# A change to a kernel

A Trainium2 kernel in raw Bass. Each change is traced through the code before it is run; then its result is given, and at the end why.

## The inputs

From the reference program:

~~~python
D_MODEL = 2048
BATCH = 1
SEQ = 128
DEPTH = 2
DEC_BATCH = 1
DEC_SEQ = 256
PAST_LEN = 128
GRID_W = 64
EXPAND = 2
E_MIX = EXPAND * D_MODEL
E_A = E_MIX // 2
E_B = E_MIX - E_A
HEAD_DIM = 128
N_HEADS_A = E_A // HEAD_DIM
NA_ROWS = 8
NA_COLS = 16
NA_QB = 16
NA_KS = NA_QB + NA_COLS
SHORT_CONV = 3
E_C = E_MIX
CONF_CONV = 31
N_EVEN = (DEPTH + 1) // 2
N_ODD = DEPTH // 2
ALPHA = (2.0 * DEPTH) ** 0.25
BETA = (8.0 * DEPTH) ** -0.25
LN_EPS = 1e-5
NEG_BIG = -1e30
kernel_name = "hybrid_natten_shortconv_conformer_dit_step"
_drawn_inputs = setup_inputs
def setup_inputs(seed: int = 0) -> dict:
    key = jax.random.key(seed)
    ks = jax.random.split(key, 24)
    f32 = jnp.float32
    nrm = lambda k, s: jax.random.normal(k, s, f32)
    return {
        "x_prompt": nrm(ks[0], (BATCH, SEQ, D_MODEL)),
        "x_sample": nrm(ks[1], (DEC_BATCH, DEC_SEQ, D_MODEL)),
        "cache_k": nrm(ks[2], (DEC_BATCH, N_EVEN, PAST_LEN, N_HEADS_A, HEAD_DIM)),
        "cache_v": nrm(ks[3], (DEC_BATCH, N_EVEN, PAST_LEN, N_HEADS_A, HEAD_DIM)),
        "c": nrm(ks[4], (DEC_BATCH, D_MODEL)),
        "c_ctx": nrm(ks[5], (D_MODEL,)),
        "w_ada": nrm(ks[6], (DEPTH, D_MODEL, 3 * D_MODEL)) * D_MODEL ** -0.5,
        "b_ada": nrm(ks[7], (DEPTH, 3 * D_MODEL)) * 0.01,
        "ln_g": 1.0 + 0.01 * nrm(ks[8], (DEPTH, D_MODEL)),
        "ln_b": 0.01 * nrm(ks[9], (DEPTH, D_MODEL)),
        "w_in_even": nrm(ks[10], (N_EVEN, D_MODEL, 4 * E_A + 4 * E_B)) * D_MODEL ** -0.5,
        "conv_short_w": nrm(ks[11], (N_EVEN, SHORT_CONV, E_B)) * SHORT_CONV ** -0.5,
        "rpb": 0.02 * nrm(ks[12], (N_EVEN, N_HEADS_A, 2 * NA_ROWS - 1, 2 * NA_COLS - 1)),
        "w_out_even": nrm(ks[13], (N_EVEN, E_MIX, D_MODEL)) * (E_MIX ** -0.5) * BETA,
        "w_in_odd": nrm(ks[14], (N_ODD, D_MODEL, 3 * E_C)) * D_MODEL ** -0.5,
        "conv_conf_w": nrm(ks[15], (N_ODD, CONF_CONV, E_C)) * CONF_CONV ** -0.5,
        "conv_conf_b": 0.01 * nrm(ks[16], (N_ODD, E_C)),
        "ln_conf_g": 1.0 + 0.01 * nrm(ks[17], (N_ODD, E_C)),
        "ln_conf_b": 0.01 * nrm(ks[18], (N_ODD, E_C)),
        "w_out_odd": nrm(ks[19], (N_ODD, E_C, D_MODEL)) * (E_C ** -0.5) * BETA,
    }
def setup_inputs(seed=0):
    import zlib
    import numpy as np
    out = dict(_drawn_inputs(seed))
    spreads = {}
    factors = {'cache_k': 4.48,
     'cache_v': 4.059,
     'b_ada': 5.251,
     'ln_g': 12.908,
     'ln_b': 12.911,
     'rpb': 200.0,
     'conv_conf_b': 23.292,
     'ln_conf_g': 200.0,
     'ln_conf_b': 200.0}
    for name, (base, spread) in spreads.items():
        noise = np.random.default_rng([zlib.crc32(name.encode()), seed]).standard_normal(out[name].shape)
        drawn = base * np.exp(spread * noise) if base else spread * noise
        out[name] = __import__('jax').numpy.asarray(drawn.astype(out[name].dtype))
    for name, factor in factors.items():
        out[name] = (out[name] * factor).astype(out[name].dtype)
    return out
~~~

## The kernel

This version passes the check below. Parts that the changes do not touch are left out, as marked.

~~~python
from contextlib import ExitStack
import concourse.bass as bass
from concourse import mybir
ALU = mybir.AluOpType
ACT = mybir.ActivationFunctionType
AX_X = mybir.AxisListType.X
F32 = mybir.dt.float32
F32R = mybir.dt.float32r
ds = bass.ds
P = 128
D = 2048
KD = D // P
TC, TL = 128, 256
T = TC + TL
E_MIX = 4096
KE = E_MIX // P
HEADS = 16
GRID_W = 64
# ... lines 19 to 22 left out
RPB_R, RPB_C = 2 * NA_ROWS - 1, 2 * NA_COLS - 1
# ... lines 24 to 28 left out
SLAB_K = 8
# ... lines 30 to 40 left out
        self.bodies, self.order = bodies, order
# ... lines 42 to 44 left out
        self.nraw, self.nw, self.na = len(order), len(self.weights), len(self.maps)
# ... lines 46 to 75 left out
CHUNK = 4 * P
# ... lines 77 to 85 left out
for _n, _pair in enumerate(PAIRS):
# ... lines 87 to 103 left out
for _c in range(1, KE):
# ... lines 105 to 109 left out
while _gate < KE - 4:
# ... lines 111 to 113 left out
ODD = Phase(OUT0, 1, _order)
ODD_STRIP = {name: s for s, name in enumerate(ODD_STRIPS)}
ODD_LAST = [ODD.weights.index((s, 1)) for s in range(ODD.nstrips)]
PAIRS_ODD = ODD.nw // 2
NORM_FROM = ODD_TAIL // 2 + 5
NORM = {NORM_FROM + n: range(4 * n, 4 * n + 4) for n in range(KE // 4)}
SPLIT = {PAIRS_ODD - 2 + n: range(4 * n, 4 * n + 4) for n in range(KE // 4)}
def odd_ready(n):
    return [(s, name) for s, name in enumerate(ODD_STRIPS) if ODD_LAST[s] in (2 * n - 2, 2 * n - 1)]
# ... lines 123 to 125 left out
ADDED = {}
for _t in range(KD):
    _body, _pair = (1, 3 + _t) if _t < 4 else (_t // 4 + 1, 1 + _t % 4) if _t < KD - 4 else (3, 6 + (_t > KD - 4))
    ADDED.setdefault((_body, _pair), []).append(_t)
POOLED = KD - 2
# ... lines 131 to 139 stand in the diff
    def enter(self, i, per):
        self.base += self.k
        self.i, self.per, self.k = i, per, 0
    def leave(self, bodies):
        assert self.k == self.per, (self.k, self.per)
        self.base += self.per * bodies
# ... lines 146 to 149 left out
def program(nc, xT, w_ada, w_in_even, w_out_even, w_in_odd, w_out_odd, params, conf_w, rpb,
            cache_k, cache_v, mask, ident, yT, new_k, new_v):
    ctx = ExitStack()
    with ctx:
        sb = lambda name, shape, dt=F32: nc.alloc_sbuf_tensor(name, [P] + shape, dt)
        sem = lambda name: ctx.enter_context(nc.semaphore(name))
# ... lines 156 to 161 left out
        at, _ = arena("input_or_high", KE * T * 4)
        h_hi = placed("h_hi", [KD, T], F32R, at)
        h_lo = placed("h_lo", [KD, T], F32R, at + KD * T * 4)
        o_hi = placed("o_hi", [KE, T], F32R, at)
        at, _ = arena("mixed", KE * T * 4)
        o = placed("o", [KE, T], F32, at)
        o_lo = placed("o_lo", [KE, T], F32R, at)
        maps = [placed(f"map{m}", [2, CHUNK], F32, at + m * 8 * CHUNK) for m in range(MAP_RING)]
        raw = [sb(f"raw{s}", [SLAB_K, P]) for s in range(RING)]
        raw_flat = [r[:].rearrange("p t n -> p (t n)") for r in raw]
        w_hi = [sb(f"w_hi{s}", [SLAB_K, P], F32R) for s in range(RING)]
        w_lo = [sb(f"w_lo{s}", [SLAB_K, P], F32R) for s in range(RING)]
# ... lines 174 to 176 left out
        mod_next = sb("mod_next", [2, KD, 2])
        eyes = sb("eye", [P + 2])
        eye, pick = eyes[:, 0:P], eyes[:, P:P + 2]
        ones = sb("ones", [P])
        at, _ = arena("blocks", 4 * T * 4)
        full = [placed(f"full{e}", [T], F32, at + e * T * 4) for e in range(2)]
        pivot = placed("pivot", [T], F32, at + 2 * T * 4)
# ... lines 184 to 186 left out
        rstd = placed("rstd", [T], F32, at + T * 4)
        square = [placed(f"square{e}", [T], F32, at + (2 + e) * T * 4) for e in range(2)]
# ... lines 189 to 212 left out
        cw = scratch("cw", [KE, TAPS])
# ... lines 214 to 217 left out
        lg = [scratch(f"lg{e}", [T]) for e in range(4)]
        at = base
        rows = scratch("rows", [2, CHUNK])
        bank = [nc.alloc_psum_tensor(f"bank{b}", [P, 512], F32) for b in range(8)]
        STRIP = bank[0:4]
# ... lines 223 to 228 stand in the diff
            .rearrange("h r (q c) -> h q r c", q=GRID_W)[:, :, :, 0:GRID_W]
        def par_of(name):
            a, b = PARAMS[name]
            return par[:, a:b]
        raw_landed = [sem(f"raw_landed{s}") for s in range(RING)]
        slots_found = sem("slots_found")
        map_landed = [sem(f"map_landed{m}") for m in range(MAP_RING)]
        map_used = sem("map_used")
        hi_ready = sem("hi_ready")
        lo_ready = [sem("lo_ready_even"), sem("lo_ready_odd")]
        slab_used = sem("slab_used")
        ada_used = sem("ada_used")
        bank_free = [sem(f"bank_free{s}") for s in range(RING)]
        x_landed = [sem(f"x_landed{j}") for j in range(GROUPS)]
        eye_landed, params_landed = sem("eye_landed"), sem("params_landed")
        cond_cleared = sem("cond_cleared")
        conf_w_landed = sem("conf_w_landed")
        cond_ready = sem("cond_ready")
        rows_out, turned, mod_ready = sem("rows_out"), sem("turned"), sem("mod_ready")
        gates_stored, gates_landed = [sem(f"gates_stored{e}") for e in range(2)], [sem(f"gates_landed{e}") for e in range(4)]
        consts_ready = sem("consts_ready")
        dve_step = sem("dve_step")
        full_ready, top_ready = sem("full_ready"), sem("top_ready")
        h_ready = sem("h_ready")
        part_turned, part_summed = sem("part_turned"), sem("part_summed")
        att_T, att_S, att_PT, att_O = (sem(n) for n in ("att_T", "att_S", "att_PT", "att_O"))
        vk_ready, max_ready, exp_ready, recip_ready, p_ready, pt_ready = (
            sem(n) for n in ("vk_ready", "max_ready", "exp_ready", "recip_ready", "p_ready", "pt_ready"))
        head_done = sem("head_done")
        skewed, bias_landed, cache_landed, bias_ready = (
            sem(n) for n in ("skewed", "bias_landed", "cache_landed", "bias_ready"))
# ... lines 260 to 266 stand in the diff
            sem(n) for n in ("u_ready", "pivot_ready", "pivot_applied", "energy_ready"))
        mean_taken, mean_known, context_ready = sem("mean_taken"), sem("mean_known"), sem("context_ready")
        inv_var_ready, rstd_ready = sem("inv_var_ready"), sem("rstd_ready")
        un_ready, us_ready, mixed_ready = (sem(n) for n in ("un_ready", "us_ready", "mixed_ready"))
        def evicted(eng, ph, i, s):
            b, value = ph.bank(i, s)
            eng.wait_ge(bank_free[b], value + 1)
        def low_half(eng, ph, i, k):
            slot, _ = ph.raw(i, "w", k)
            mine = ph.w(0, k) % RING
            eng.wait_ge(hi_ready, ph.w(i, k) + 1)
            eng.tensor_tensor(w_lo[mine][:], raw[slot][:], w_hi[mine][:].bitcast(F32), ALU.subtract)\
               .then_inc(lo_ready[k % 2], 1)
        block = ctx.enter_context(nc.Block())
        @block.sync
        def _(sp):
# ... lines 283 to 287 left out
            def load(ph, i, r, src):
# ... lines 289 to 296 left out
                sp.dma_start(raw_flat[slot], src).then_inc(raw_landed[slot], 16)
# ... lines 298 to 342 left out
        def _(pe):
# ... lines 344 to 346 left out
            def slab(ph, i, k, hi, lo, blocks_ready=None, t0=0, t1=SLAB_K):
                s, q = ph.weights[k]
                b, value = ph.bank(i, s)
                out = STRIP[b][:, 0:T]
                slot = ph.w(0, k) % RING
                odd, ready = ph.low(i, k)
                if t0 == 0:
                    if q == 0:
                        pe.wait_ge(bank_free[b], value)
                    pe.wait_ge(lo_ready[odd], ready)
                for t in range(t0, t1):
                    kk = q * SLAB_K + t
                    last = q == ph.parts - 1 and t == SLAB_K - 1
                    if blocks_ready:
                        pe.wait_ge(blocks_ready[0], blocks_ready[1] + kk + 1)
                    pe.matmul(out, w_hi[slot][:, t, :], hi[:, kk, :], start=(kk == 0), stop=False)
                    pe.matmul(out, w_hi[slot][:, t, :], lo[:, kk, :], start=False, stop=False)
                    mm = pe.matmul(out, w_lo[slot][:, t, :], hi[:, kk, :], start=False, stop=last)
                if t1 == SLAB_K:
                    mm.then_inc(slab_used, 1)
            def map_slots(j, a, q):
# ... lines 368 to 372 left out
                for g in range(4):
                    kk, n = 2 * q + g, first + g // 2
                    mm = pe.matmul(bank[B_S1 + a][32 * g:32 * g + 32, 0:CHUNK], cond[:, kk, :],
                                   maps[n % MAP_RING][:, g % 2, :], start=(q == 0), stop=(q == PARTS - 2))
                    if g % 2:
                        mm.then_inc(map_used, 1)
            def turn_rows(j, a):
                pe.wait_ge(rows_out, 2 * j + a + 1)
                pe.wait_ge(mod_ready, j + 1)
                for b in range(4):
                    n = 2 * (4 * a + b)
                    mm = pe.matmul(bank[B_S0][:, n:n + 2], rows[:, a, b * P:(b + 1) * P], pick, start=True, stop=True)
                mm.then_inc(turned, 1)
# ... lines 386 to 403 left out
            pe.wait_ge(h_ready, KD)
            pe.sem_inc(head_done, 1)
            def even_head(i, first):
                def strip(s):
                    k = EVEN.weights.index((s, 0))
                    slab(EVEN, i, k, h_hi, h_lo)
                    slab(EVEN, i, k + 1, h_hi, h_lo)
                for k in range(IN_START if first else 0, 8):
                    slab(EVEN, i, k, h_hi, h_lo)
# ... lines 413 to 416 left out
                for j in range(3):
                    ins = pe.transpose(bank[B_V][:, j * P:(j + 1) * P], vT[:, j * P:(j + 1) * P], eye)
                ins.then_inc(att_T, 1)
                slab(EVEN, i, 2 * XIN_, h_hi, h_lo)
                pe.wait_ge(ada_used, EVEN.a(i, PARTS - 1) + 1 + RING)
                for n in range(8):
                    ins = pe.transpose(bank[B_S0 + n // 4][:, n % 4 * P:(n % 4 + 1) * P],
                                       part[:, n % 2, n // 2 * P:(n // 2 + 1) * P], eye)
                ins.then_inc(part_turned, 1)
                slab(EVEN, i, 2 * XIN_ + 1, h_hi, h_lo)
# ... lines 427 to 429 left out
                for qt, b in ((0, B_S0), (1, B_S1)):
                    q_tile = qT[:, TC + qt * P:TC + (qt + 1) * P]
                    pe.matmul(bank[b][:, 0:TL], q_tile, kT[:, TC:T], start=True, stop=True)
                    pe.matmul(bank[b][:, TL:TL + P], q_tile, kcT[:], start=True, stop=True)
                pe.matmul(bank[B_MISC][:, 0:P], qT[:, 0:TC], kT[:, 0:TC], start=True, stop=True).then_inc(att_S, 1)
                strip(BG_)
                slab(EVEN, i, 2 * GB_, h_hi, h_lo)
                pe.wait_ge(p_ready, i + 1)
                for j in range(3):
                    for qt in range(2):
                        n = 2 * j + qt
                        pe.transpose(bank[B_S0 + n // 4][:, n % 4 * P:(n % 4 + 1) * P],
                                     prob[:, qt * 3 * P + j * P:qt * 3 * P + (j + 1) * P], eye)
                pe.transpose(bank[B_S1][:, 2 * P:3 * P], prob[:, 6 * P:7 * P], eye).then_inc(att_PT, 1)
                slab(EVEN, i, 2 * GB_ + 1, h_hi, h_lo)
                pe.wait_ge(pt_ready, 2 * i + 2)
                pe.wait_ge(vk_ready, i + 1)
                pe.matmul(bank[B_V][:, 0:TC], vk[:, 0, :], probT[:, 6, :], start=True, stop=True)
                for j, v in enumerate((vk[:, 1, :], vk[:, 2, :], cv[:])):
                    mm = pe.matmul(bank[B_V][:, TC:T], v, probT[:, 2 * j:2 * j + 2, :].rearrange("p a b -> p (a b)"),
                                   start=(j == 0), stop=(j == 2))
                mm.then_inc(att_O, 1)
            even_head(0, True)
            with pe.Fori(1, EVEN.bodies) as i:
                even_head(i, False)
            def pivot_sum(tile):
# ... lines 456 to 480 stand in the diff
            for k, t in RAMP:
                ahead(k, t)
            for k in range(6, ODD.nw):
                slab(ODD, 0, k, h_hi, h_lo)
                if k == 12:
# ... lines 486 to 492 stand in the diff
            act.sem_inc(slab_used, RING)
            def split_high(ph, i, pair):
                for k in (2 * pair, 2 * pair + 1):
                    high_half(ph, i, k)
            def high_half(ph, i, k):
# ... lines 498 to 501 left out
                act.activation(w_hi[mine][:], raw[slot][:], ACT.Copy).then_inc(hi_ready, 1)
# ... lines 503 to 509 left out
            for t in range(KD):
                act.wait_ge(full_ready, t + 1)
                act.activation(h_hi[:, t, :], full[t % 2][:], ACT.Copy).then_inc(top_ready, 1)
# ... lines 513 to 517 left out
            def even_head(i, first):
# ... lines 519 to 525 left out
                strip_out(V_, vT[:], ACT.Copy)
                act.wait_ge(kt_free, i + 1)
                strip_out(K_, kT[:], ACT.Copy)
                split_high(EVEN, i, 4)
                strip_out(Q_, qT[:], ACT.Copy)
                strip_out(GA_, o[:, ds(i, 1), :], ACT.Silu)
                split_high(EVEN, i, 5)
                strip_out(CG_, o[:, ds(i + HEADS, 1), :], ACT.Copy)
                act.wait_ge(att_T, i + 1)
                act.wait_ge(kt_free, i + 1)
                act.activation(vk[:].rearrange("p a b -> p (a b)"), bank[B_V][:, 0:3 * P], ACT.Copy).then_inc(vk_ready, 1)
# ... lines 537 to 539 left out
                for n, (a, b) in enumerate(((0, 3), (3, 6), (6, 7))):
# ... lines 541 to 544 left out
                for n, (a, b) in enumerate(((0, 3), (3, 6), (6, 7))):
                    p = prob[:, a * P:b * P]
                    ins = act.activation(p, p, ACT.Copy, scale=stat[:, 3, n:n + 1])
# ... lines 548 to 550 left out
                act.activation(probT[:, 0:4, :].rearrange("p a b -> p (a b)"), bank[B_S0][:], ACT.Copy)\
                   .then_inc(pt_ready, 1)
                act.activation(probT[:, 4:7, :], bank[B_S1][:, 0:3 * P].rearrange("p (a b) -> p a b", a=3),
                               ACT.Copy).then_inc(pt_ready, 1)
                strip_out(GB_, sgb[:], ACT.Silu)
            even_head(0, True)
            with act.Fori(1, EVEN.bodies) as i:
                even_head(i, False)
            def out_projection(ph, layer):
                def advance(n):
                    k = n - 2
                    if 0 <= k < KE:
# ... lines 563 to 565 left out
                        act.activation(o_hi[:, k, :], o[:, k, :], ACT.Copy).then_inc(osplit_top, 1)
                def body(i, first, last):
                    for pair in range(8):
                        if first and layer and not pair:
                            for s, (_, c) in odd_ready(PAIRS_ODD):
                                gate_out(s, c)
                        if not (last and pair == 7):
                            split_high(ph, i, pair + 1)
                        if first and layer:
                            odd_step(PAIRS_ODD + pair)
                        elif first:
                            for n in STEPS_OF.get(pair, ()):
                                advance(n)
                        for t in ADDED.get((i, pair), ()):
                            square_of(2 * layer, t, x, z_ready, KD * layer)
                for n in () if layer else STEPS_OF[-1]:
                    advance(n)
                for i in range(ph.bodies):
                    body(i, i == 0, bool(layer) and i == ph.bodies - 1)
            def square_of(call, t, src, ready, count):
                act.wait_ge(ready, count + t + 1)
                if BEFORE[call] + t >= 2:
                    act.wait_ge(square_used, BEFORE[call] + t - 1)
                act.activation(square[t % 2][:], src[:, t, :], ACT.Square).then_inc(squared, 1)
            def root(call, to):
                act.wait_ge(inv_var_ready, call + 1)
                act.activation(to, rstd[:], ACT.Sqrt).then_inc(rstd_ready, 1)
            def affine(layer, t):
                g, b = (par_of(n)[:, layer * KD + t:layer * KD + t + 1] for n in ("ln_g", "ln_b"))
                act.activation(x[:, t, :], x[:, t, :], ACT.Identity, bias=b, scale=g).then_inc(x_ready, 1)
            out_projection(OUT0, 0)
            split_high(ODD, 0, 1)
            act.activation(cond[:, 0, 0:1], ones[:, 0:1], ACT.Sqrt)
            root(0, bank[B_S0][:, 0:T])
            for t in range(KD):
# ... lines 601 to 611 stand in the diff
                act.sem_inc(gates_stored[e], 16)
            def gate_out(s, c):
                act.wait_ge(slab_used, ODD.used(0, s))
                act.wait_ge(gates_stored[c % 2], 16 * (c // 2 + 1))
                b, _ = ODD.bank(0, s)
# ... lines 617 to 630 left out
            def odd_step(n):
                for k in SPLIT.get(n, ()):
                    act.wait_ge(mixed_ready, k + 1)
                    if k == 0:
                        act.wait_ge(slab_used, ODD.w(0, ODD.nw - 5) + 1 + RING)
                    if k == KD // 2:
                        act.wait_ge(slab_used, OUT1.w0 + RING)
                    act.activation(o_hi[:, k, :], o[:, k, :], ACT.Copy).then_inc(osplit_top, 1)
                for k in NORM.get(n, ()):
                    g, b = (par_of(name)[:, k:k + 1] for name in ("conf_g", "conf_lb"))
                    act.wait_ge(un_ready, k + 1)
                    act.activation(o[:, k, :], o[:, k, :], ACT.Silu, bias=b, scale=g).then_inc(us_ready, 1)
                    if 4 <= k + 2 < KE:
                        gate_in(k + 2)
            for n in range(PAIRS_ODD):
# ... lines 646 to 654 left out
                for s, (kind, c) in odd_ready(n):
                    if kind == "b" and c == 3:
                        act.wait_ge(pivot_applied, 1)
                        square_of(1, 0, o, u_ready, 0)
                        square_of(1, 1, o, u_ready, 0)
                    elif kind == "b" and c > 3:
                        square_of(1, c - 2, o, u_ready, 0)
                if n == ODD_TAIL // 2 + 2:
                    square_of(1, KE - 2, o, u_ready, 0)
                if n == ODD_TAIL // 2 + 3:
                    square_of(1, KE - 1, o, u_ready, 0)
                if n == NORM_FROM - 1:
                    for k in range(4):
                        gate_in(k)
                    root(1, rstd_bank)
                odd_step(n)
# ... lines 671 to 682 stand in the diff
            steps = Steps()
            def step(ins):
                ins.then_inc(dve_step, 1)
                dve.wait_ge(dve_step, steps.passed())
            def alternate(ins, chains=2, starts=False):
# ... lines 688 to 691 left out
            def split_low(ph, i, pair):
                low_half(dve, ph, i, 2 * pair)
            def modulate(layer, t):
                if t >= 2:
                    dve.wait_ge(h_ready, layer * KD + t - 1)
                for c, (a, b) in enumerate(((0, TC), (TC, T))):
                    ins = dve.tensor_scalar(full[t % 2][:, a:b], x[:, t, a:b],
                                            mod[:, 3 * layer + 1, t, c:c + 1], mod[:, 3 * layer, t, c:c + 1],
                                            ALU.mult, ALU.add)
                ins.then_inc(full_ready, 1)
            def input_low(layer, t):
                dve.wait_ge(top_ready, layer * KD + t + 1)
# ... lines 704 to 710 stand in the diff
                bb = par_of("b_ada")[:, a * KD:b * KD].rearrange("p (s t c) -> p s t c", t=KD, c=1)\
                    .to_broadcast([P, b - a, KD, 2])
                for s in range(a, b):
                    bs = par_of("b_ada")[:, s * KD:(s + 1) * KD].rearrange("p (t c) -> p t c", c=1)\
                        .to_broadcast([P, KD, 2])
                    step(dve.tensor_tensor(mod[:, s, :, :], mod[:, s, :, :], bs, ALU.add))
                for s in range(a, b):
                    if s % 3 == 1:
                        step(dve.tensor_scalar(mod[:, s, :, :], mod[:, s, :, :], 1.0, None, ALU.add))
            dve.memset(ones[:], 1.0).then_inc(consts_ready, 1)
            dve.wait_ge(params_landed, 16)
            def row_out(j, a):
# ... lines 723 to 725 left out
                dve.tensor_copy(rows[:, a, :], bank[B_S1 + a][:, 0:CHUNK]).then_inc(rows_out, 1)
            def finish(j):
                dve.wait_ge(turned, 2 * j + 2)
                for a in range(2):
                    bb = par_of("b_ada")[:, a * KD + 4 * j:a * KD + 4 * j + 4].rearrange("p (t c) -> p t c", c=1)\
                        .to_broadcast([P, 4, 2])
                    got = bank[B_S0][:, 8 * a:8 * a + 8].rearrange("p (t c) -> p t c", c=2)
                    ins = dve.scalar_tensor_tensor(mod[:, a, 4 * j:4 * j + 4, :], got, float(a), bb, ALU.add, ALU.add)
# ... lines 734 to 736 left out
                for t in range(4 * j, 4 * j + 4):
                    modulate(0, t)
                    if t > 4 * j:
                        input_low(0, t - 1)
                input_low(0, 4 * j + 3)
            step(dve.memset(cx[:], 0.0))
            mod_flat = mod[:].rearrange("p s t c -> p (s t c)")
            def even_head(i, first):
                left = list(range(EVEN.na))
                def map_ahead():
# ... lines 747 to 749 left out
                    for t in range(2):
                        for c in range(2):
                            w, by = raw_flat[slot][:, t * CHUNK:(t + 1) * CHUNK], cond[:, 2 * k + t, c:c + 1]
                            to = part[:, c, :]
                            if k == t == 0:
                                ins = dve.tensor_scalar(to, w, by, None, ALU.mult)
                            else:
                                ins = dve.scalar_tensor_tensor(to, w, by, to, ALU.mult, ALU.add)
# ... lines 758 to 801 left out
                ins = dve.tensor_tensor(cx[:, 2 + TC:2 + T], STRIP[XIN_ % RING][:, TC:T], mix[:, TC:T], ALU.mult)
# ... lines 803 to 805 left out
                for tap in range(3):
                    wt = par_of("short_w")[:, ds(i + tap * KD, 1)]
                    for a, b, z in ((0, TC, 0), (TC, T, 1)):
                        src, dst = cx[:, a + z + tap:b + z + tap], mix[:, a:b]
                        if tap == 0:
                            ins = dve.tensor_scalar(dst, src, wt, None, ALU.mult)
                        else:
                            ins = dve.scalar_tensor_tensor(dst, src, wt, dst, ALU.mult, ALU.add)
# ... lines 814 to 824 left out
                dve.tensor_scalar(stat[:, 0, :], stat[:, 2, :], -1.0, None, ALU.mult).then_inc(max_ready, 1)
# ... lines 826 to 828 left out
                ins = dve.tensor_tensor(mix, mix, STRIP[BG_ % RING][:, 0:T], ALU.mult)
# ... lines 830 to 837 left out
                dve.tensor_tensor(head, head, bank[B_V][:, 0:T], ALU.mult).then_inc(head_done, 1)
# ... lines 839 to 845 left out
            def split_mixed(layer, k):
                dve.wait_ge(osplit_top, layer * KE + k + 1)
                dve.tensor_tensor(o_lo[:, k, :], o[:, k, :], o_hi[:, k, :].bitcast(F32), ALU.subtract)\
                   .then_inc(osplit_ready, 1)
            def odd_step(n):
                def scale(k):
                    dve.wait_ge(mean_taken, k + 1)
                    dve.tensor_tensor(o[:, k, :], o[:, k, :], rstd_bank, ALU.mult).then_inc(un_ready, 1)
                for k in NORM.get(n, ()):
                    dve.tensor_tensor(o[:, k, :], o[:, k, :], mean_bank, ALU.subtract).then_inc(mean_taken, 1)
# ... lines 856 to 861 left out
            def out_projection(ph, layer):
# ... lines 863 to 866 left out
                def body(i, first, last):
                    for pair in range(8):
                        if not (last and pair == 7):
                            split_low(ph, i, pair + 1)
                        if first and layer:
                            odd_step(PAIRS_ODD + pair)
                        elif first:
                            for n in STEPS_OF.get(pair, ()):
                                advance(n)
                        if i == 0 and pair == 5:
                            for t in range(4):
                                if layer:
                                    dve.wait_ge(x_ready, t + 1)
                                dve.tensor_scalar(x[:, t, :], x[:, t, :], ALPHA, None, ALU.mult).then_inc(x_scaled, 1)
                            if not layer:
                                next_modulation()
                        if i == 1 and pair == 2:
                            dve.wait_ge(pivot_ready, 2 * layer + 1)
                            step(dve.tensor_scalar(bank[B_S0][:, 0:T], bank[B_S1][:, 0:T], 1.0 / P, None, ALU.mult))
                            for t in range(4):
                                dve.wait_ge(z_added, 4 * layer + t + 1)
                                dve.tensor_tensor(x[:, t, :], x[:, t, :], bank[B_S0][:, 0:T], ALU.subtract)\
                                   .then_inc(z_ready, 1)
                        if i == 1 and pair in (3, 4, 5):
                            for t in range(4 * pair - 8, 4 * pair - 4):
                                if layer:
                                    dve.wait_ge(x_ready, t + 1)
                                dve.scalar_tensor_tensor(x[:, t, :], x[:, t, :], ALPHA, bank[B_S0][:, 0:T],
                                                         ALU.mult, ALU.subtract).then_inc(x_scaled, 1)
                        for s in {6: (0, 1), 7: (2, 3)}.get(pair, ()):
# ... lines 897 to 899 left out
                            for c, (a, b) in reversed(tuple(enumerate(((0, TC), (TC, T))))):
                                g = mod[:, 3 * layer + 2, t, c:c + 1]
                                ins = dve.scalar_tensor_tensor(x[:, t, a:b], STRIP[s][:, a:b], g, x[:, t, a:b],
                                                               ALU.mult, ALU.add)
# ... lines 904 to 906 left out
                            else:
                                ins.then_inc(z_ready, 1)
                                dve.wait_ge(z_ready, KD * layer + t + 1)
# ... lines 910 to 912 left out
                for i in range(ph.bodies):
                    body(i, i == 0, bool(layer) and i == ph.bodies - 1)
            def next_modulation():
                g, b = (par_of(n)[:, 0:KD].rearrange("p (t c) -> p t c", c=1).to_broadcast([P, KD, 2])
                        for n in ("ln_g", "ln_b"))
                step(dve.tensor_tensor(mod_next[:, 0, :, :], mod[:, 4, :, :], g, ALU.mult))
                step(dve.tensor_tensor(mod_next[:, 1, :, :], mod[:, 4, :, :], b, ALU.mult))
                step(dve.tensor_tensor(mod_next[:, 1, :, :], mod_next[:, 1, :, :], mod[:, 3, :, :], ALU.add))
            def moments(call, width, mean=None):
# ... lines 922 to 935 stand in the diff
                for t in range(2):
                    center(t)
                dve.wait_ge(rstd_ready, 1)
                for t in range(KD):
                    if t < 2:
                        dve.wait_ge(centered, t + 1)
                    else:
                        dve.wait_ge(pool_centered, t - 1)
                    scale(t)
# ... lines 945 to 951 stand in the diff
                    if t == 12:
                        odd, ready = ODD.low(0, 2)
# ... lines 954 to 977 stand in the diff
                wt = cw[:, ds(c, 1), tap:tap + 1].rearrange("p a b -> p (a b)")
                a = acc[tap % 2]
                if tap == 0:
                    ins = dve.tensor_scalar(a, src, wt, par_of("conf_b")[:, ds(c, 1)], ALU.mult, ALU.add)
                elif tap == 1:
                    for a0, b0, z in ((0, TC, 0), (TC, T, HALO)):
                        ins = dve.scalar_tensor_tensor(a[:, a0 + z:b0 + z], src[:, a0 + z:b0 + z], wt, pivot[:, a0:b0],
                                                       ALU.mult, ALU.subtract)
                elif tap < TAPS - 1:
                    ins = dve.scalar_tensor_tensor(a, src, wt, a, ALU.mult, ALU.add)
# ... lines 988 to 991 left out
                for a0, b0, z in ((0, TC, 0), (TC, T, HALO)):
                    ins = dve.scalar_tensor_tensor(to[:, a0:b0], src[:, a0 + z:b0 + z], wt, a[:, a0 + z:b0 + z],
                                                   ALU.mult, ALU.add)
                step(ins)
                for a0, b0, z in ((0, TC, 0), (TC, T, HALO)):
                    ins = dve.tensor_tensor(to[:, a0:b0], to[:, a0:b0], acc[1][:, a0 + z:b0 + z], ALU.add)
                ins.then_inc(u_ready, 1)
                dve.wait_ge(u_ready, c + 1)
            def product(c):
# ... lines 1001 to 1005 left out
                dve.tensor_tensor(u[:, HALO:HALO + TC], STRIP[b][:, 0:TC], sig[c % 2][:, 0:TC], ALU.mult)
                dve.tensor_tensor(u[:, 2 * HALO + TC:2 * HALO + T], STRIP[b][:, TC:T], sig[c % 2][:, TC:T], ALU.mult)\
# ... lines 1008 to 1010 left out
            for c in range(KE):
                for tap in range(TAPS):
                    conv_tap(c % 2, c, tap)
                if c == 1:
                    dve.wait_ge(pivot_ready, 2)
                    step(dve.tensor_scalar(pivot[:], bank[B_S1][:, 0:T], 1.0 / P, None, ALU.mult))
                    for t in range(2):
                        ins = dve.tensor_tensor(o[:, t, :], o[:, t, :], pivot[:], ALU.subtract)
                    ins.then_inc(pivot_applied, 1)
                if c < KE - 1:
                    product(c + 1)
            moments(1, E_MIX, mean_bank)
            dve.wait_ge(rstd_ready, 2)
            odd, ready = ODD.low(0, 2 * NORM_FROM)
            dve.wait_ge(lo_ready[odd], ready)
            for n in range(NORM_FROM, PAIRS_ODD):
                split_low(ODD, 0, n + 1)
# ... lines 1028 to 1034 stand in the diff
            pool.sem_inc(kt_free, 1)
            def skew_of(first, last, dr0, dr1):
                at = first * RPB_R * RPB_C + (dr0 + NA_ROWS - ROWS) * RPB_C + NA_COLS - GRID_W
                src = bass.AP(rpb.tensor, at, [[RPB_R * RPB_C, last - first], [RPB_C, dr1 - dr0], [0, GRID_W],
                                               [1, SKEW_W - 1]])
                pool.dma_start(skew[first:last, dr0:dr1, :, 0:SKEW_W - 1], src).then_inc(skewed, 16)
            pool.wait_ge(h_ready, KD // 4)
# ... lines 1042 to 1045 left out
            def bias_of(i):
# ... lines 1047 to 1054 left out
                pool.tensor_tensor(bias[:], bias[:], msk[:], ALU.add).then_inc(bias_ready, 1)
            def context_out(i):
# ... lines 1057 to 1059 left out
                pool.dma_start(new_k[ds(i, 1)].rearrange("a d t -> (a d) t"), kT[:, 0:TC]).then_inc(kv_stored, 16)
# ... lines 1061 to 1064 left out
            pool.wait_ge(h_ready, KD)
# ... lines 1066 to 1074 left out
            def add_with_square(call, t, src, ready, count):
                pool.wait_ge(ready, count + t + 1)
                pool.wait_ge(total_ready, CLEARED[call] + t)
                pool.tensor_tensor(total[:], total[:], src[:, t, :], ALU.add).then_inc(total_ready, 1)
                pool.wait_ge(squared, BEFORE[call] + t + 1)
                pool.wait_ge(energy_ready, CLEARED[call] + t)
                pool.tensor_tensor(energy[:], energy[:], square[t % 2][:], ALU.add).then_inc(energy_ready, 1)
                pool.wait_ge(energy_ready, CLEARED[call] + t + 1)
                pool.sem_inc(square_used, 1)
            def clear_sums(call, width):
                if call:
                    pool.wait_ge(mean_done, call)
                    pool.wait_ge(square_used, BEFORE[call])
                pool.memset(total[:], 0.0).then_inc(total_ready, 1)
                pool.memset(energy[:], LN_EPS * width / P).then_inc(energy_ready, 1)
            def odd_step(n):
                for k in NORM.get(n, ()):
                    pool.wait_ge(gates_landed[k % 4], 16 * (k // 4 + 1))
                    pool.wait_ge(us_ready, k + 1)
                    pool.tensor_tensor(o[:, k, :], o[:, k, :], lg[k % 4][:], ALU.mult).then_inc(mixed_ready, 1)
# ... lines 1095 to 1107 stand in the diff
                for i in range(ph.bodies):
                    body(i, i == 0, bool(layer) and i == ph.bodies - 1)
            out_projection(OUT0, 0)
            pool.dma_start(cw[:], conf_w).then_inc(conf_w_landed, 16)
            odd, ready = ODD.low(0, 0)
            pool.wait_ge(lo_ready[odd], ready)
            low_half(pool, ODD, 0, 2)
            pool.wait_ge(mean_known, 1)
            for t in range(2, KD):
                pool.tensor_tensor(x[:, t, :], x[:, t, :], pivot[:], ALU.subtract).then_inc(pool_centered, 1)
                if t == KD - 5:
                    low_half(pool, ODD, 0, 3)
            low_half(pool, ODD, 0, 5)
            clear_sums(1, E_MIX)
            odd, ready = ODD.low(0, 4)
            pool.wait_ge(lo_ready[odd], ready)
            for n in range(2, PAIRS_ODD):
                if n < NORM_FROM:
                    low_half(pool, ODD, 0, 2 * n + 2)
                low_half(pool, ODD, 0, 2 * n + 3)
                for s, (kind, c) in odd_ready(n):
                    if kind == "b" and c == 3:
                        pool.wait_ge(pivot_applied, 1)
                        add_with_square(1, 0, o, u_ready, 0)
                        add_with_square(1, 1, o, u_ready, 0)
                    elif kind == "b" and c > 3:
# ... lines 1134 to 1145 stand in the diff
_beside = [(j, a, q) for j in (2, 3) for a in range(2) for q in range(0, PARTS, 2)][4:]
WITH_MAPS = {at: [divmod(n, SLAB_K) for n in range(3 * m, min(3 * m + 3, 4 * SLAB_K))] for m, at in enumerate(_beside)}
_INS = ["xT", "w_ada", "w_in_even", "w_out_even", "w_in_odd", "w_out_odd", "params", "conf_w", "rpb",
        "cache_k", "cache_v", "mask", "ident"]
_OUTS = [("yT", (P, KD, T)), ("new_k", (HEADS, P, TC)), ("new_v", (1, 1, TC, HEADS, P))]
def kernel(**inputs):
# ... lines 1152 to 1157 left out
    def slabs(w):
        k, n = w.shape
        return w.reshape(k // (SLAB_K * P), SLAB_K, P, n // P, P).transpose(3, 0, 2, 1, 4)\
            .reshape(n // P, k // (SLAB_K * P), P, SLAB_K * P)
# ... lines 1162 to 1171 left out
    a["conf_w"] = a["conv_conf_w"][0].reshape(TAPS, KE, P).transpose(2, 1, 0)
# ... lines 1173 to 1190 left out
    y = r["out_yT_dram"].transpose(2, 1, 0).reshape(T, D)
    return (y[None, 0:TC], y[None, TC:T], r["out_new_k_dram"].transpose(2, 0, 1)[None, None], r["out_new_v_dram"])
~~~

## The check

Each version is built for the chip and then run in the instruction-level simulator with its race detector on. The run must end, and the outputs must be finite and agree with the reference within bounds. A version can fail by a data race, a semaphore race, a deadlock, NaN or inf, wrong values, a read of memory that it has not written, or a refusal by the build. The simulator fills memory that was never written with NaN and refuses most reads of bytes that still belong to an earlier tile. The race detector takes semaphore waits and drains, with what follows from them, as order. Queue order serves between TensorE's matmuls and transposes, except in the row-tile case below; on another engine it does not order a compute instruction's write after an earlier compute instruction's read, whatever the distance. It also counts as data races, when nothing orders them, two engines on one PSUM bank and 32-partition quadrant, reads included; two matmuls from different row tiles of one tiling mode into one bank and quadrant; and two Pool instructions in which different Q7 cores both read or both write the same 16 partitions, the cores being counted from each operand's start partition. A wait on an engine's compute instruction covers its earlier compute instructions. Most reads of SBUF or PSUM bytes last written under another tensor's name are refused, padding included.

## Change 1, to the kernel above

~~~diff
--- before.py
+++ after.py
@@ -131,9 +131,9 @@
 CALLS = (POOLED, KE - 2, POOLED)
 BEFORE = (0, KD, KD + KE)
 CLEARED = (1, 2 + POOLED, 3 + POOLED + KE - 2)
-BY_POOL = (2, 5, 8, 11, 14)
-BY_DVE = tuple(t for t in range(KD) if t not in BY_POOL)
-LAST_ORDER = (0, 2, 1, 3, 5, 4, 6, 8, 7, 9, 11, 10, 12, 14, 13, 15)
+CENTERED_BY_DVE = (0, 2, 4, 6, 8, 10)
+CENTERED_BY_POOL = tuple(t for t in range(KD) if t not in CENTERED_BY_DVE)
+LAST_ORDER = (0, 1, 2, 3, 4, 5, 6, 7, 8, 9, 10, 11, 12, 13, 14, 15)
 class Steps:
     def __init__(self):
         self.base, self.k, self.i, self.per = 0, 0, 0, 0
@@ -223,6 +223,7 @@
         B_V, B_S0, B_S1, B_MISC = 4, 5, 6, 7
         acc = [bank[b][:, 0:PADW - 2 * HALO] for b in (B_V, B_MISC)]
         mean_bank, rstd_bank = bank[B_V][:, 0:T], bank[B_MISC][:, 0:T]
+        made = [bank[b][:, 0:T] for b in (B_V, B_MISC)]
         skew = nc.dram_tensor("skew", (HEADS, N_DR, GRID_W, SKEW_W), F32, kind="Internal").ap()
         gates = nc.dram_tensor("gates", (KE, P, T), F32, kind="Internal").ap()
         window = skew.rearrange("h r q c -> h r (q c)")[:, :, GRID_W - 1:GRID_W - 1 + GRID_W * (SKEW_W - 1)]\
@@ -260,7 +261,7 @@
         kv_stored, kt_free, y_stored = sem("kv_stored"), sem("kt_free"), sem("y_stored")
         osplit_top, osplit_ready = sem("osplit_top"), sem("osplit_ready")
         z_added, z_ready, x_scaled, total_ready = (sem(n) for n in ("z_added", "z_ready", "x_scaled", "total_ready"))
-        pool_centered, pool_scaled = sem("pool_centered"), sem("pool_scaled")
+        pool_centered = sem("pool_centered")
         mean_done, centered, squared, square_used, scaled, x_ready = (
             sem(n) for n in ("mean_done", "centered", "squared", "square_used", "scaled", "x_ready"))
         u_ready, pivot_ready, pivot_applied, energy_ready = (
@@ -456,25 +457,30 @@
                 pe.matmul(bank[B_S1][:, 0:T], ones[:], tile, start=True, stop=True).then_inc(pivot_ready, 1)
             def out_projection(ph, layer):
                 for i in range(ph.bodies):
-                    for k in range(ph.nw):
+                    for k in range(ph.nw if i < ph.bodies - 1 else ph.nw - 1):
                         slab(ph, i, k, o_hi, o_lo, (osplit_ready, KE * layer) if i == 0 and k % 4 == 0 else None)
                         if i == 1 and k == 2:
                             pe.wait_ge(z_added, 4 * layer + 1)
                             pivot_sum(x[:, 0, :])
-                stats(2 * layer, x, KD, z_ready, KD * layer)
-            def stats(call, src, blocks, ready, count):
+                slab(ph, ph.bodies - 1, ph.nw - 1, o_hi, o_lo, None, 0, SLAB_K // 2)
+                gathered(2 * layer)
+                last_blocks(2 * layer, x, (KD - 2,), KD, z_ready, KD * layer)
+                slab(ph, ph.bodies - 1, ph.nw - 1, o_hi, o_lo, None, SLAB_K // 2, SLAB_K)
+                last_blocks(2 * layer, x, (KD - 1,), KD, z_ready, KD * layer)
+            def gathered(call):
                 pe.wait_ge(total_ready, CLEARED[call] + CALLS[call])
                 pe.matmul(bank[B_S1][:, 0:T], ones[:], total[:], start=True, stop=False)
                 pe.wait_ge(energy_ready, CLEARED[call] + CALLS[call])
                 pe.matmul(bank[B_S0][:, 0:T], ones[:], energy[:], start=True, stop=False)
-                for t in (blocks - 2, blocks - 1):
+            def last_blocks(call, src, tiles, blocks, ready, count):
+                for t in tiles:
                     pe.wait_ge(ready, count + t + 1)
                     mm = pe.matmul(bank[B_S1][:, 0:T], ones[:], src[:, t, :], start=False, stop=(t == blocks - 1))
                     if t == blocks - 1:
                         mm.then_inc(mean_done, 1)
                     pe.wait_ge(squared, BEFORE[call] + t + 1)
-                    mm = pe.matmul(bank[B_S0][:, 0:T], ones[:], square[t % 2][:], start=False, stop=(t == blocks - 1))
-                mm.then_inc(square_used, 2)
+                    pe.matmul(bank[B_S0][:, 0:T], ones[:], square[t % 2][:], start=False, stop=(t == blocks - 1))\
+                      .then_inc(square_used, 1)
             out_projection(OUT0, 0)
             def ahead(k, t):
                 slab(ODD, 0, k, h_hi, h_lo, (h_ready, KD) if k in (0, 3) else None, t, t + 1)
@@ -486,7 +492,8 @@
                     pe.wait_ge(u_ready, 1)
                     pivot_sum(o[:, 0, :])
                 if k == ODD_TAIL + 6:
-                    stats(1, o, KE, u_ready, 0)
+                    gathered(1)
+                    last_blocks(1, o, (KE - 2, KE - 1), KE, u_ready, 0)
             out_projection(OUT1, 1)
         @block.scalar
         def _(act):
@@ -601,11 +608,11 @@
                 act.wait_ge(scaled, t + 1)
                 if t >= 2:
                     act.wait_ge(h_ready, KD + t - 1)
-                act.activation(full[t % 2][:, TC:T], x[:, t, TC:T], ACT.Identity,
+                act.activation(made[t % 2][:, TC:T], x[:, t, TC:T], ACT.Identity,
                                bias=mod_next[:, 1, t, 1:2], scale=mod_next[:, 0, t, 1:2]).then_inc(full_ready, 1)
                 act.wait_ge(full_ready, KD + t + 1)
                 act.wait_ge(context_ready, t + 1)
-                act.activation(h_hi[:, t, :], full[t % 2][:], ACT.Copy).then_inc(top_ready, 1)
+                act.activation(h_hi[:, t, :], made[t % 2], ACT.Copy).then_inc(top_ready, 1)
                 if t in (10, 11):
                     high_half(ODD, 0, t - 6)
             for e in range(2):
@@ -671,12 +678,8 @@
             out_projection(OUT1, 1)
             act.activation(cond[:, 0, 0:1], ones[:, 0:1], ACT.Sqrt)
             root(2, bank[B_S0][:, 0:T])
-            root(2, rstd[:])
             for t in LAST_ORDER:
-                if t in BY_POOL:
-                    act.wait_ge(pool_scaled, BY_POOL.index(t) + 1)
-                else:
-                    act.wait_ge(scaled, KD + BY_DVE.index(t) + 1)
+                act.wait_ge(scaled, KD + t + 1)
                 affine(1, t)
         @block.vector
         def _(dve):
@@ -704,7 +707,7 @@
                 dve.wait_ge(full_ready, layer * KD + t + 1)
                 if layer:
                     dve.wait_ge(context_ready, t + 1)
-                dve.tensor_tensor(h_lo[:, t, :], full[t % 2][:], h_hi[:, t, :].bitcast(F32),
+                dve.tensor_tensor(h_lo[:, t, :], made[t % 2] if layer else full[t % 2][:], h_hi[:, t, :].bitcast(F32),
                                   ALU.subtract).then_inc(h_ready, 1)
             def ada_bias(sections):
                 a, b = sections
@@ -922,14 +925,15 @@
                 dve.wait_ge(mean_done, call + 1)
                 dve.tensor_scalar(pivot[:], bank[B_S1][:, 0:T], 1.0 / width, None, ALU.mult).then_inc(mean_known, 1)
                 dve.wait_ge(mean_known, call + 1)
-                step(dve.tensor_tensor(rstd[:], pivot[:], pivot[:], ALU.mult))
+                step(dve.scalar_tensor_tensor(rstd[:], bank[B_S1][:, 0:T], 1.0 / width, pivot[:], ALU.mult, ALU.mult))
                 if mean is not None:
                     step(dve.tensor_copy(mean, pivot[:]))
                 dve.wait_ge(square_used, BEFORE[call] + (KE if call == 1 else KD))
                 step(dve.scalar_tensor_tensor(rstd[:], bank[B_S0][:, 0:T], 1.0 / width, rstd[:], ALU.mult, ALU.subtract))
                 dve.reciprocal(rstd[:], rstd[:]).then_inc(inv_var_ready, 1)
             def center(t):
-                dve.tensor_tensor(x[:, t, :], x[:, t, :], pivot[:], ALU.subtract).then_inc(centered, 1)
+                dve.scalar_tensor_tensor(x[:, t, :], bank[B_S1][:, 0:T], -1.0 / D, x[:, t, :],
+                                         ALU.mult, ALU.add).then_inc(centered, 1)
             def scale(t):
                 dve.tensor_tensor(x[:, t, :], x[:, t, :], bank[B_S0][:, 0:T], ALU.mult).then_inc(scaled, 1)
             def normalise_input():
@@ -945,7 +949,7 @@
                     dve.wait_ge(scaled, t + 1)
                     if t >= 2:
                         dve.wait_ge(h_ready, KD + t - 1)
-                    dve.tensor_scalar(full[t % 2][:, 0:TC], x[:, t, 0:TC], mod_next[:, 0, t, 0:1],
+                    dve.tensor_scalar(made[t % 2][:, 0:TC], x[:, t, 0:TC], mod_next[:, 0, t, 0:1],
                                       mod_next[:, 1, t, 0:1], ALU.mult, ALU.add).then_inc(context_ready, 1)
                     if t:
                         input_low(1, t - 1)
@@ -954,24 +958,27 @@
                         dve.wait_ge(lo_ready[odd], ready)
                         low_half(dve, ODD, 0, 4)
                 input_low(1, KD - 1)
-            def normalise_output(tiles):
-                for n, t in enumerate(tiles):
-                    center(t)
-                    if n:
-                        dve.wait_ge(centered, 2 + n)
-                        if n == 1:
-                            dve.wait_ge(rstd_ready, 3)
-                        scale(tiles[n - 1])
-                dve.wait_ge(centered, 2 + len(tiles))
-                scale(tiles[-1])
+            def normalise_output():
+                center(0)
+                center(2)
+                dve.wait_ge(rstd_ready, 3)
+                for t in range(KD):
+                    if t in CENTERED_BY_DVE:
+                        dve.wait_ge(centered, 2 + CENTERED_BY_DVE.index(t) + 1)
+                    else:
+                        dve.wait_ge(pool_centered, KD - 2 + CENTERED_BY_POOL.index(t) + 1)
+                    scale(t)
+                    if t + 4 in CENTERED_BY_DVE:
+                        center(t + 4)
             out_projection(OUT0, 0)
             dve.wait_ge(kv_stored, 32 * HEADS)
             for e in range(2):
                 step(dve.memset(up[e][:], 0.0))
-                step(dve.memset(acc[e], 0.0))
             moments(0, D)
             normalise_input()
             step(dve.memset(pivot[:], 0.0))
+            for e in range(2):
+                step(dve.memset(acc[e], 0.0))
             dve.wait_ge(conf_w_landed, 16)
             def conv_tap(e, c, tap):
                 src = up[e][:, tap:tap + PADW - 2 * HALO]
@@ -1028,7 +1035,7 @@
                 odd_step(n)
             out_projection(OUT1, 1)
             moments(2, D)
-            normalise_output(BY_DVE)
+            normalise_output()
         @block.gpsimd
         def _(pool):
             pool.memset(cond[:], 0.0).then_inc(cond_cleared, 1)
@@ -1095,13 +1102,16 @@
             def out_projection(ph, layer):
                 def body(i, first, last):
                     for pair in range(8):
-                        if not (last and pair == 7):
+                        ends = i == ph.bodies - 1 and pair == 7
+                        if not ends:
                             low_half(pool, ph, i, 2 * pair + 3)
                         if first and layer:
                             odd_step(PAIRS_ODD + pair)
                         for t in ADDED.get((i, pair), ()):
                             if t < POOLED:
                                 add_with_square(2 * layer, t, x, z_ready, KD * layer)
+                        if ends and not last:
+                            low_half(pool, ph, i, 2 * pair + 3)
                 if not layer:
                     pool.wait_ge(head_done, HEADS + 1)
                 clear_sums(2 * layer, D)
@@ -1134,12 +1144,9 @@
                         add_with_square(1, c - 2, o, u_ready, 0)
                 odd_step(n)
             out_projection(OUT1, 1)
-            pool.wait_ge(inv_var_ready, 3)
-            for n, t in enumerate(BY_POOL):
+            pool.wait_ge(mean_known, 3)
+            for t in CENTERED_BY_POOL:
                 pool.tensor_tensor(x[:, t, :], x[:, t, :], pivot[:], ALU.subtract).then_inc(pool_centered, 1)
-                pool.wait_ge(pool_centered, KD - 2 + n + 1)
-                pool.wait_ge(rstd_ready, 4)
-                pool.tensor_tensor(x[:, t, :], x[:, t, :], rstd[:], ALU.mult).then_inc(pool_scaled, 1)
 STEPS_OF = {-1: range(0, 8), 0: range(8, 12), 1: range(12, 16), 2: range(16, 20), 3: range(20, 24),
             4: range(24, 29), 5: range(29, KE + 3)}
 EVEN_STEPS = 6 + PARTS * 3
~~~

### Trace

1. The hunks, in order.
   - Constants: `CENTERED_BY_DVE` (6 tiles) and `CENTERED_BY_POOL` (10 tiles) replace `BY_POOL`/`BY_DVE`. `LAST_ORDER` becomes ascending.
   - `made` names columns 0:T of banks 4 (`B_V`) and 7 (`B_MISC`). `pool_scaled` is removed.
   - PE: the last slab of an output projection is cut at `SLAB_K // 2`. `stats` becomes `gathered` and `last_blocks`, and `square_used` rises by 1 per tile.
   - ACT: the layer-1 input is written to and read from `made`. The second `root(2, ...)` goes, and `scaled` alone gates `affine`.
   - DVE: `input_low`, `moments`, `center`, the context half in `made`, `normalise_output`, and the move of the `acc` memsets.
   - Pool: `low_half` of the next phase moves behind the additions in the last pair, and the final tail only centers.

2. Can the cut last slab deadlock? In an output projection `k % 4 == 0` takes the `osplit_ready` waits, which fits weights laid out q-major, so slabs 12 to 15 end strips 0 to 3. Slab 15 is strip 3, tile 15. Before it, PE has completed slabs 12, 13 and 14, so `z_ready` for tile 14 needs nothing from slab 15. `gathered` needs 14 pool additions, tiles 0 to 13, whose strips also ended earlier. The first half of slab 15 waits for `lo_ready`, and Pool makes slab 15's low half at pair 6 (2*6+3 = 15), before the moved call. The second half has no new wait, and tile 15 is awaited only after it. No cycle appears in the printed lines.

3. Do the `square_used` counts still hold? Pool gives 14 per output call. ACT's square of tile 14 needs `BEFORE + 13` and that of tile 15 needs `BEFORE + 14`, both reached by Pool. PE adds one for each of tiles 14 and 15, making 16, which is the value in `moments`. For call 1 the sum is 30 + 2 = 32 = `KE`. The counts agree.

4. Does slab 15's open accumulation in bank 3 suffer from the statistics matmuls? Those write banks 6 and 5, and the Trainium skill's PSUM page limits a `first_mm` clear to the one bank of its output. Bank 3's group keeps its bits.

5. Are the new `moments` and `center` operands legal? `scalar_tensor_tensor(rstd[:], bank[B_S1]..., 1.0 / width, pivot[:], ...)` has one PSUM tensor input, and so has `center`. The values are mean*mean and x - mean. `mean_done` is carried by the last matmul into `B_S1`. During centering ACT's `root` writes `B_S0`, a different bank. Nothing fails here.

6. Now `made`, trip t = 0. ACT runs:
   `act.wait_ge(scaled, t + 1)`, then `act.activation(made[t % 2][:, TC:T], ...).then_inc(full_ready, 1)`.
   DVE runs `scale(t)`, then `dve.wait_ge(scaled, t + 1)`, then `dve.tensor_scalar(made[t % 2][:, 0:TC], ...).then_inc(context_ready, 1)`.
   Hunk offsets place ACT's wait directly below `for t in range(KD):` at line 600, and DVE's wait directly below `scale(t)` at line 944, so no unseen line stands between.
   Both instructions write bank 4 on all 128 partitions: ACT columns 128 to 383, DVE columns 0 to 127. Both are released by the same event, `scaled` = 1.

7. Does any wait order the two writes? ACT waits on `context_ready` only after its write, ahead of the `h_hi` copy. DVE waits on `full_ready` only in `input_low(1, t)`, which runs in the next trip, after its context write. In trip 0 DVE goes from `scaled` >= 1 straight to the write. Neither write follows the other.

8. Middle trip t = 5, bank 7. ACT needs `scaled` >= 6 and `h_ready` >= 20, and DVE needs the same two values. `h_ready` 20 comes from `input_low(1, 3)`, which protects the previous contents of the bank but says nothing between the two fresh writes. Last trip t = 15: `scaled` 16 and `h_ready` 30 on both sides, the same shape. All 16 trips contain the unordered pair.

9. Do disjoint columns excuse it? The old `full` buffers were SBUF, where disjoint columns are harmless. In PSUM, the Trainium skill's page on PSUM says that ScalarE and VectorE accesses to one bank and 32-partition quadrant at the same time raise `PSUM_COLLISION`, even at disjoint columns, and that a colliding write is mostly dropped. The check counts the pair as a data race too. This suspicion stands.

10. Other accesses to `made`. ACT's `h_hi` copy waits for `full_ready` and `context_ready`; DVE's `input_low` waits for `top_ready`, so those reads follow in turn. DVE's write for t+1 goes to the other bank. The reuse at t+2 is gated by `h_ready` of tile t, after both readers. Only the pair of writes is open.

11. Moved `acc` memsets: they overwrite banks 4 and 7 after `normalise_input()`. `step(dve.memset(pivot[:], 0.0))` comes first and waits for its own completion, which covers DVE's final read in `input_low(1, 15)`. ACT's last read is covered by `top_ready`. The convolution therefore starts from zeros across the halo gaps.

12. Final tail: DVE centers 0 and 2, then at each t centers t+4 where listed: t = 0 gives 4, t = 2 gives 6, t = 4 gives 8, t = 6 gives 10. The indices in `CENTERED_BY_DVE` match the order of `centered` counts 3 to 8. Pool's counts start above 14 = `KD - 2`, matching layer 0's tiles 2 to 15. Pool's reads of `pivot` follow `mean_known` 3. `scaled` reaches KD + 16 in tile order, and `affine` waits `KD + t + 1`. This part is consistent.

13. Weighing: the output-projection split, the counts and the tail close. The layer-1 input step places an ACT write and a DVE write on one PSUM bank with only a common predecessor, on every schedule and first at tile 0. It precedes any numerical consequence, so the race detector is forecast to report a data race there.

Verdict before the run: it fails with a data race (chance of passing: 4 in 100).

### Result

The version failed with a data race.

~~~text
PsumBankConflict: PSUM bank conflict (core 0): Activation WRITE(bank4) and the earlier DVE WRITE(bank4) both use PSUM bank 4, partitions 0-31, and nothing orders them: the earlier instruction is DVE instruction #1323 and engine Activation is only synchronized with DVE instructions through #1322.
Prior Instruction I-13910 : DVE TensorScalarPtr wait:S[scaled]>=1 out=[dt.float32@bank4_set:[[512, 128], [1, 128]]] in=[dt.float32@x_set:[[6144, 128], [1, 128]], dt.float32@mod_next_set:[[64, 128], [1, 1]], dt.float32@mod_next_set+32:[[64, 128], [1, 1]]] op0=AluOpType.mult reverse0=False op1=AluOpType.add reverse1=False apply_transpose=False is_tensor_scalar_addr=False is_scalar_tensor_tensor=False is_tensor_tensor_scan=False negate_second_output=False  update:S[context_ready]++1
Current Instruction I-11467 : ACT Activation wait:S[scaled]>=1 out=[dt.float32@bank4_set+128:[[512, 128], [1, 256]]] in=[dt.float32@x_set+128:[[6144, 128], [1, 256]], dt.float32@mod_next_set+33:[[64, 128], [1, 1]], dt.float32@mod_next_set+1:[[64, 128], [1, 1]], 0] func=ActivationFunctionType.Identity  update:S[full_ready]++1
~~~

## Trying a fix

Steps 6 to 9 found this fault: DVE instruction #1323 writes columns 0 to 127 of `bank4_set`, and the Activation write at offset 128 also waits only for `scaled` >= 1, with DVE known through #1322. Moving ACT's `context_ready` wait ahead of its write orders each pair. Separately, Pool's new `mean_known` wait leaves ACT's tile 15 square read unordered; `squared` supplies that.

~~~diff
--- before.py
+++ after.py
@@ -609,8 +609,8 @@
                 if t >= 2:
                     act.wait_ge(h_ready, KD + t - 1)
+                act.wait_ge(context_ready, t + 1)
                 act.activation(made[t % 2][:, TC:T], x[:, t, TC:T], ACT.Identity,
                                bias=mod_next[:, 1, t, 1:2], scale=mod_next[:, 0, t, 1:2]).then_inc(full_ready, 1)
                 act.wait_ge(full_ready, KD + t + 1)
-                act.wait_ge(context_ready, t + 1)
                 act.activation(h_hi[:, t, :], made[t % 2], ACT.Copy).then_inc(top_ready, 1)
                 if t in (10, 11):
@@ -1146,4 +1146,5 @@
             out_projection(OUT1, 1)
             pool.wait_ge(mean_known, 3)
+            pool.wait_ge(squared, BEFORE[2] + KD)
             for t in CENTERED_BY_POOL:
                 pool.tensor_tensor(x[:, t, :], x[:, t, :], pivot[:], ALU.subtract).then_inc(pool_centered, 1)
~~~

DVE's context write for a tile needs nothing from ACT's write for that tile, so the moved wait adds no cycle and covers both banks in all 16 trips. `squared` reaches `BEFORE[2] + KD` after the final square, before Pool overwrites tile 15. The remaining risk is `square_used`: PE's single increment for the next-to-last tile is not ordered after Pool's last one, although call 0 ran past it unreported. A pass is likely. Chance of passing: 80 in 100.

The patched version passed the check.

The pass confirms that moving the `context_ready` wait lets the pair through; the patched version was not run on a chip. This is a cure. ACT's half can no longer overlap DVE's. No run tested the `squared` wait alone, and it holds all ten Pool centerings though only tile 15 needs it. `last_blocks` could still wait for `square_used` at `BEFORE[call] + t`; the pass came without that.

## Why change 1 failed

The rule comes from the check and from the Trainium skill's PSUM page: two engines may not use one bank and quadrant unordered, even at disjoint columns. Before the change the two halves went to the SBUF buffers `full`, where disjoint columns did not meet, so a common predecessor was enough.

A chip can be harmed too where the two writes meet in time: a colliding write is mostly dropped, and the run ends with an error status.

The trace in hindsight. The forecast was right. Steps 6 to 9 decided it, with the correct pair at tile 0.

Step 12 is false: "This part is consistent". `CENTERED_BY_POOL` contains 15, and Pool waits only for `mean_known` 3. `mean_done` precedes PE's wait for the square of tile 15, so Pool may write `x` tile 15 while ACT reads it. Before the change tile 15 was centered by DVE, after its `square_used` wait in `moments`, and Pool's removed `inv_var_ready` wait would have covered the tile too. The patched version adds the `squared` wait; no run tried it without one.

Step 3 is false in "both reached by Pool": 13 Pool increments plus PE's first also make 14, since Pool's fourteenth `sem_inc` is unordered with it. The square's data stay safe, because PE has already waited for Pool's fourteenth `energy_ready` addition. PE's increment is not ordered after Pool's fourteenth increment, whereas the old increment of 2 came after the square of tile 15 and so after ACT's wait for 14. The patched version leaves this as it was, and the check reported nothing. Step 13's "the counts and the tail close" repeats the error of step 12.

Step 2's strip order rested on left-out lines.

To carry over. When a buffer filled by two engines moves from SBUF to PSUM, check that one engine's write is ordered after the other's, or that they use different banks or quadrants; a common predecessor is not enough. When a wait is replaced by an earlier one, list every read and write that the old wait covered.
